# A change to a kernel

A Trainium2 kernel in Tile for eight cores. Each change is traced through the code before it is run; then its result is given, and at the end why.

## The inputs

From the reference program:

~~~python
D_MODEL = 2048
BATCH = 1
SEQ = 256
DEPTH = 1
HEAD_DIM = 128
A_HEADS = 4
MOBA_BLOCK = 256
MOBA_TOPK = 3
MOBA_Q_CHUNK = 64
B_HEADS = 4
FOX_Q_BLOCK = 128
CONV_CH = 512
CONV_WIDTH = 31
D_Q_HEADS = 8
D_KV_HEADS = 2
D_HEAD_DIM = 64
WINDOW = 128
N_BUCKETS = 32
MAX_DISTANCE = 1024
N_BIAS_HEADS = A_HEADS + D_Q_HEADS
N_BRANCHES = 4
D_FF = -(-8 * D_MODEL // (3 * 256)) * 256
RMS_EPS = 1e-6
LN_EPS = 1e-5
A_W = A_HEADS * HEAD_DIM
B_W = B_HEADS * HEAD_DIM
D_QW = D_Q_HEADS * D_HEAD_DIM
D_KVW = D_KV_HEADS * D_HEAD_DIM
IN_SPLITS = (A_W, A_W, A_W, B_W, B_W, B_W, B_HEADS, 2 * CONV_CH, D_QW, D_KVW, D_KVW, N_BRANCHES * D_MODEL)
IN_OFFSETS = tuple(int(v) for v in np.cumsum(IN_SPLITS)[:-1])
IN_W = int(sum(IN_SPLITS))
kernel_name = 'hybrid_gated_moba_fox_conformer_swa'
_drawn_inputs = setup_float32
def setup_float32(seed: int = 0) -> dict:
    key = jax.random.key(0)
    ks = jax.random.split(key, 24)
    d = D_MODEL
    return {
        'x': _normal(ks[0], (BATCH, SEQ, d), 1.0),
        'c': _normal(ks[1], (BATCH, d), 1.0),
        'rel_bias': _normal(ks[2], (N_BUCKETS, N_BIAS_HEADS), 0.5),
        'w_mod': _normal(ks[3], (DEPTH, d, 6 * d), 0.5 * d ** -0.5),
        'b_mod': _normal(ks[4], (DEPTH, 6 * d), 0.02),
        'mix_norm_pre': 1.0 + _normal(ks[5], (DEPTH, d), 0.05),
        'mix_norm_post': 1.0 + _normal(ks[6], (DEPTH, d), 0.05),
        'w_in': _normal(ks[7], (DEPTH, d, IN_W), d ** -0.5),
        'fox_bias': jax.random.uniform(ks[8], (DEPTH, B_HEADS), jnp.float32, minval=1.0, maxval=4.0),
        'conv_w': _normal(ks[9], (DEPTH, CONV_WIDTH, CONV_CH), CONV_WIDTH ** -0.5),
        'conv_b': _normal(ks[10], (DEPTH, CONV_CH), 0.02),
        'conv_ln_g': 1.0 + _normal(ks[11], (DEPTH, CONV_CH), 0.05),
        'conv_ln_b': _normal(ks[12], (DEPTH, CONV_CH), 0.02),
        'sinks': _normal(ks[13], (DEPTH, D_Q_HEADS), 1.0),
        'w_branch_a': _normal(ks[14], (DEPTH, A_W, d), A_W ** -0.5),
        'w_branch_b': _normal(ks[15], (DEPTH, B_W, d), B_W ** -0.5),
        'w_branch_c': _normal(ks[16], (DEPTH, CONV_CH, d), CONV_CH ** -0.5),
        'w_branch_d': _normal(ks[17], (DEPTH, D_QW, d), D_QW ** -0.5),
        'w_out': _normal(ks[18], (DEPTH, d, d), d ** -0.5),
        'ffn_norm_pre': 1.0 + _normal(ks[19], (DEPTH, d), 0.05),
        'ffn_norm_post': 1.0 + _normal(ks[20], (DEPTH, d), 0.05),
        'w_ffn_gate': _normal(ks[21], (DEPTH, d, D_FF), d ** -0.5),
        'w_ffn_up': _normal(ks[22], (DEPTH, d, D_FF), d ** -0.5),
        'w_ffn_down': _normal(ks[23], (DEPTH, D_FF, d), D_FF ** -0.5),
    }
def setup_float32(seed=0):
    import zlib
    import numpy as np
    out = dict(_drawn_inputs(seed))
    spreads = {}
    factors = {'mix_norm_pre': 3.018,
     'mix_norm_post': 3.629,
     'conv_b': 7.81,
     'conv_ln_g': 5.115,
     'conv_ln_b': 27.658,
     'sinks': 22.089,
     'ffn_norm_pre': 2.962,
     'ffn_norm_post': 4.12}
    for name, (base, spread) in spreads.items():
        noise = np.random.default_rng([zlib.crc32(name.encode()), seed]).standard_normal(out[name].shape)
        drawn = base * np.exp(spread * noise) if base else spread * noise
        out[name] = __import__('jax').numpy.asarray(drawn.astype(out[name].dtype))
    for name, factor in factors.items():
        out[name] = (out[name] * factor).astype(out[name].dtype)
    return out
def setup_inputs():
    return {k: jnp.asarray(v).astype(jnp.bfloat16) for k, v in setup_float32(0).items()}
~~~

## The kernel

This version passes the check below. Parts that the changes do not touch are left out, as marked.

~~~python
import math
from concourse import mybir, bass, masks
BF = mybir.dt.bfloat16
F32 = mybir.dt.float32
AF = mybir.ActivationFunctionType
OP = mybir.AluOpType
AX = mybir.AxisListType
ET = mybir.EngineType
AXES = ("core_a", "core_b", "hbm")
G8 = [list(range(8))]
NEG = -1.0e30
D = 2048
FF = 704
OFF_BF = 3072
# ... lines 15 to 23 left out
def input_shard_spec():
    col = (None, None, AXES)
    row = (None, AXES, None)
    return {
        "w_branch_a": col, "w_branch_b": col, "w_branch_c": col, "w_branch_d": col,
        "w_out": row, "w_ffn_gate": col, "w_ffn_up": col, "w_ffn_down": row,
# ... lines 30 to 34 left out
def kernel(tc, ins, outs):
    nc = tc.nc
    out = outs[0]
    V, S, T, P, SP = nc.vector, nc.scalar, nc.tensor, nc.gpsimd, nc.sync
    pid = nc.partition_id()
    grp = pid // 4
    hh = pid % 4
    w_in = ins["w_in"]
    with tc.sbuf_pool(name="sb", bufs=1) as sb, tc.psum_pool(name="ps", bufs=8) as pp, \
# ... lines 44 to 49 left out
        def warm(n):
            w = bank("warm")
            for _ in range(n):
                T.matmul(w[:, 0:256], lhsT=ones[:], rhs=tri[:], start=True, stop=True)
        def wload(out_, in_, depth=4):
            i = SP.dma_start(out=out_, in_=in_, allow_slow_non_contiguous=True)
            if len(chain) >= depth:
                tc.add_manual_dep(i.ins, chain[-depth].name,
                                  mybir.DependencyInfo(mybir.DependencyClass.Sync, mybir.DependencyReason.DATA), reason="depth")
            chain.append(i.ins)
        def hold(ap):
            V.memset(ap, 0.0)
        def exchange(name, dst, src, pats):
            with tc.collective(replica_groups=G8, shared_outs=list(dst), sems=1, stream=name) as cc:
                (r,) = cc.sems
                tot = 0
                for d, s, kw in zip(dst, src, pats):
                    tot += cc.remote_dma_broadcast_einops(d, s, remote_sem=r, **kw)
                cc.wait_inc(r, tot, acquire=list(dst))
        AG = dict(repeat="R p f -> S p R f")
        def modw(sec, q):
            return ins["w_mod"][0, 1024 * q:1024 * q + 1024, bass.ds(pid * 256 + sec * 2048, 256)].rearrange("(c p) f -> p c f", p=128)
        def modw4(sec, q):
            return ins["w_mod"][0, 512 * q:512 * q + 512, bass.ds(pid * 256 + sec * 2048, 256)].rearrange("(c p) f -> p c f", p=128)
        def small(out_, in_):
            SP.dma_start(out=out_, in_=in_, allow_slow_non_contiguous=True)
# ... lines 76 to 79 left out
        foxb = sb.tile([128, 1], BF, name="foxb")
        sink = sb.tile([128, 1], BF, name="sink")
        lnv = sb.tile([128, 2, 4], BF, name="lnv")
        m1 = [sb.tile([128, 8, 512], BF, name=f"m1{i}", tag="m8", bufs=3) for i in range(2)]
        x_sb = sb.tile([128, 2, D], BF, name="x_sb", tag="xA")
        vrow = [(0, "mix_norm_pre"), (2, "mix_norm_post"), (4, "ffn_norm_pre"), (6, "ffn_norm_post")]
        def vload(i, nm):
            small(v1[i:i + 2], ins[nm][0, :].rearrange("(k p) -> k p", p=128))
        wload(x_sb[:, 0], ins["x"][0, 0:128, :])
        small(v0[:], ins["c"][0, :].rearrange("(k p) -> k p", p=128))
        wload(m1[0][:, :, 0:256], modw(0, 0))
        wload(m1[0][:, :, 256:512], modw(1, 0), depth=3)
        vload(*vrow[0])
        small(v1[8:20], ins["b_mod"][0, :].rearrange("(s r) -> s r", s=6)[:, bass.ds(pid * 256, 256)].rearrange("s (k p) -> s k p", p=128))
        wload(x_sb[:, 1], ins["x"][0, 128:256, :], depth=3)
        vload(*vrow[1])
        vload(*vrow[2])
        vload(*vrow[3])
# ... lines 98 to 104 stand in the diff
            if q == 2:
                small(rel[:, :, 0:1], ins["rel_bias"][:, bass.ds(hh, 1)].unsqueeze(0))
# ... lines 107 to 113 stand in the diff
            if q == 1:
                small(sink[:], ins["sinks"][0:1, 0:1].to_broadcast([128, 1]))
# ... lines 116 to 123 stand in the diff
        V.memset(mhalf[:], -0.5)
        ones = sb.tile([128, 128], BF, name="ones")
        V.memset(ones[:], 1.0)
        ones32 = sb.tile([128, 128], F32, name="ones32")
        V.memset(ones32[:], 1.0)
        tri = sb.tile([128, 256], BF, name="tri")
        V.memset(tri[:], -1.0)
        P.affine_select(out=tri[:], in_=tri[:], pattern=[[1, 256]], compare_op=OP.is_ge, fill=0.0, base=0, channel_multiplier=-1)
# ... lines 132 to 135 left out
        V.tensor_copy(out=flb[:], in_=flagt[:, bass.ds(pid, 1)])
        fla = sb.tile([128, 1], F32, name="fla")
        V.tensor_scalar(out=fla[:], in0=flb[:], scalar1=-1.0, scalar2=1.0, op0=OP.mult, op1=OP.add)
# ... lines 139 to 142 left out
        junk1 = sb.tile([128, 1], F32, name="junk1")
        S.activation(out=junk1[:], in_=mhalf[:, 0:1], func=AF.Tanh)
        def mod_cols(psum, n, lhs):
            for k in range(16):
                for b in range(n):
                    T.matmul(psum[:, b:b + 1], lhsT=lhs(k, b), rhs=ca[:, k:k + 1], start=k == 0 and b == 0, stop=k == 15 and b == n - 1)
# ... lines 149 to 151 left out
        xn = sb.tile([128, 2, D], BF, name="xn", tag="xB")
# ... lines 153 to 157 left out
        def mod1_mm(q, sec):
            for k in range(8 * q, 8 * q + 8):
                for b in (2 * sec, 2 * sec + 1):
                    T.matmul(mps[:, b:b + 1], lhsT=m1[q][:, k % 8, 128 * b:128 * b + 128], rhs=ca[:, k:k + 1],
# ... lines 162 to 166 left out
        def norm1_r(h):
            V.tensor_scalar(out=rst[:, h:h + 1], in0=ssq[:, h, 0:1], scalar1=ssq[:, h, 1:2], scalar2=1.0 / D, op0=OP.add, op1=OP.mult)
            V.tensor_scalar(out=rst[:, h:h + 1], in0=rst[:, h:h + 1], scalar1=1e-6, scalar2=None, op0=OP.add)
            P.tensor_tensor(out=rst[:, h:h + 1], in0=rst[:, h:h + 1], in1=mhalf[:, 0:1], op=OP.pow)
            V.tensor_scalar(out=xn[:, h], in0=x_sb[:, h], scalar1=rst[:, h:h + 1], scalar2=None, op0=OP.mult)
        def norm1_t(h):
            for k in range(16):
                T.transpose(tps(k)[:, h * 128:h * 128 + 128], xn[:, h, 128 * k:128 * k + 128], ident[:])
        norm1_sq(0)
        vcp = bank16("vcp")
        T.transpose(vcp[:, 0:16], v0[:], ident[0:16, 0:16])
        vc = sb.tile([128, 36], F32, name="vc")
        V.tensor_copy(out=vc[:, 0:16], in_=vcp[:, 0:16])
        cth = sb.tile([128, 16], F32, name="cth")
        S.activation(out=cth[:], in_=vc[:, 0:16], func=AF.Tanh, scale=0.5)
        ca = sb.tile([128, 16], BF, name="ca")
        ch = sb.tile([128, 16], F32, name="ch")
        V.tensor_scalar(out=ch[:], in0=vc[:, 0:16], scalar1=0.5, scalar2=None, op0=OP.mult)
        V.scalar_tensor_tensor(out=ca[:], in0=cth[:], scalar=1.0, in1=ch[:], op0=OP.add, op1=OP.mult)
        norm1_r(0)
        s16 = sb.tile([128, 16], F32, name="s16")
        V.tensor_reduce(out=s16[:], in_=ident[:].rearrange("p (r t) -> p t r", t=16), axis=AX.X, op=OP.add)
# ... lines 189 to 192 left out
        for u in range(2):
            V.tensor_copy(out=sel[:, u, 16 * u:16 * u + 16], in_=s16[:])
            V.tensor_copy(out=selx[:, u, 16 * u:16 * u + 16], in_=ident[:, bass.ds(pid * 16, 16)])
        selp = sb.tile([128, 64], BF, name="selp")
        V.tensor_copy(out=selp[:], in_=ident[:, bass.ds((pid % 2) * 64, 64)])
        selg = sb.tile([128, 64], BF, name="selg")
        V.tensor_copy(out=selg[:], in_=ident[:, bass.ds(grp * 64, 64)])
# ... lines 200 to 203 left out
        T.transpose(vcp1[:, 0:20], v1[:], ident[0:20, 0:20])
        V.tensor_copy(out=vc[:, 16:36], in_=vcp1[:, 0:20])
# ... lines 206 to 208 left out
        V.tensor_copy(out=mgv[:, 2:4], in_=vc[:, 16:18])
        V.tensor_copy(out=mbv[:, 0:2], in_=vc[:, 24:26])
        V.scalar_tensor_tensor(out=mbv[:, 2:4], in0=vc[:, 26:28], scalar=1.0, in1=vc[:, 16:18], op0=OP.add, op1=OP.mult)
# ... lines 212 to 217 left out
        V.tensor_tensor(out=mcs[:], in0=mps[:, 0:4], in1=mgv[:], op=OP.mult)
        V.tensor_tensor(out=mcs[:], in0=mcs[:], in1=mbv[:], op=OP.add)
        exchange("m", [modc[:]], [mcs[:]], [AG])
        norm1_t(1)
        warm(8)
        hT = sb.tile([128, 16, 256], BF, name="hT", tag="H")
        KO = (0, 10, 1, 11, 2, 3, 12, 4, 5, 13, 6, 14, 7, 8, 15, 9)
        for k in KO:
            R, b = k // 2, k % 2
            if k >= 10:
                S.activation(out=hT[:, k], in_=tps(k), func=AF.Identity, scale=modc[:, R, 2 + b:3 + b], bias=modc[:, R, b:b + 1])
            else:
                V.tensor_scalar(out=hT[:, k], in0=tps(k), scalar1=modc[:, R, 2 + b:3 + b], scalar2=modc[:, R, b:b + 1], op0=OP.mult, op1=OP.add)
# ... lines 231 to 237 stand in the diff
            V.tensor_copy(out=rv[:, k, 255:271], in_=relf[:, k, 0:16])
            for b, st in starts.items():
                if st >= lim or b < 16:
                    continue
                en = min([s for s in starts.values() if s > st] + [lim])
                V.tensor_copy(out=rv[:, k, 255 + st:255 + en], in_=relf[:, k, b:b + 1].to_broadcast([1, en - st]))
        SP.dma_start(out=rvd[:, :].unsqueeze(0), in_=rv[:])
        wg = []
        for q in range(4):
            t = sb.tile([128, 4, 1408], BF, name=f"wg{q}", tag="W4", bufs=4)
            for br in range(4):
                wload(t[:, :, 256 * br:256 * br + 256],
                      w_in[0, 512 * q:512 * q + 512, bass.ds(pid * 256 + OFF_GL + 2048 * br, 256)].rearrange("(c p) f -> p c f", p=128))
            wg.append(t)
            if q == 0:
                for k in range(2):
                    SP.dma_start(out=toep[:, k], in_=bass.AP(rvd, 512 * k + 128, [[1, 128], [1, 256]]))
        wa, wb, wc, wd = [sb.tile([128, 4, 256], BF, name=f"w{n}") for n in "abcd"]
        wload(wa[:], ins["w_branch_a"][0].rearrange("(c p) f -> p c f", p=128))
        wload(wb[:], ins["w_branch_b"][0].rearrange("(c p) f -> p c f", p=128))
        wload(wd[:], ins["w_branch_d"][0].rearrange("(q c) f -> q c f", c=4))
        wload(wc[:], ins["w_branch_c"][0].rearrange("(q c) f -> q c f", c=4))
        wo = sb.tile([128, 2, D], BF, name="wo", tag="wo")
        for u in range(2):
            for q in range(2):
                wload(wo[:, q, 1024 * u:1024 * u + 1024], ins["w_out"][0, 128 * q:128 * q + 128, 1024 * u:1024 * u + 1024])
# ... lines 264 to 292 stand in the diff
        V.tensor_scalar(out=v2c[:], in0=v2p[:, 0:32], scalar1=0.5, scalar2=None, op0=OP.mult)
        cvb = sb.tile([128, 1], F32, name="cvb")
        V.tensor_copy(out=cvb[:], in_=v2p[:, 31:32])
        lnh = sb.tile([128, 8], F32, name="lnh")
        V.tensor_scalar(out=lnh[:], in0=lnv[:].rearrange("p i c -> p (i c)"), scalar1=0.5, scalar2=None, op0=OP.mult)
        dgc = sb.tile([128, 31, 128], BF, name="dgc", tag="dg")
        def diag(a, b):
# ... lines 300 to 308 stand in the diff
        Lh = sb.tile([128, 2, 2, 128], BF, name="Lh")
# ... lines 310 to 316 stand in the diff
            S.activation(out=abs_[:, bass.ds(grp * 4 + (i + 4 - hh) % 4, 1)], in_=p_ab[:, 0:256].unsqueeze(1), func=AF.Copy)
        proj_ab(0)
# ... lines 319 to 325 stand in the diff
        V.scalar_tensor_tensor(out=hp[64:128, 0:158], in0=th[:, 98:256], scalar=1.0, in1=p_ag[0:64, 98:256], op0=OP.add, op1=OP.mult)
# ... lines 327 to 337 stand in the diff
        V.tensor_copy(out=dkT[:], in_=p_dv[0:64, 256:512])
        dvv = sb.tile([128, 2, 64], BF, name="dvv")
        V.tensor_copy(out=dvv[:].rearrange("p h f -> p (h f)"), in_=p_dv[:, 0:128])
# ... lines 341 to 347 stand in the diff
        V.tensor_scalar(out=nsink[:], in0=sink[:], scalar1=-1.0, scalar2=None, op0=OP.mult)
        ident32 = sb.tile([128, 128], F32, name="ident32")
        V.tensor_copy(out=ident32[:], in_=ident[:])
        gsum = sb.tile([128, 8, 16], F32, name="gsum")
        V.tensor_scalar(out=gsum[:], in0=s16[:].unsqueeze(1).to_broadcast([128, 8, 16]), scalar1=1.0 / D, scalar2=None, op0=OP.mult)
        gp = [[bank(f"gp{h}{i}") for i in range(2)] for h in range(2)]
        def gates(h, q, brs=range(4)):
            for br in brs:
                for b in range(2):
                    dst = gp[h][br // 2][:, 256 * (br % 2) + 128 * b:256 * (br % 2) + 128 * b + 128]
                    for k in range(4 * q, 4 * q + 4):
                        T.matmul(dst, lhsT=wg[q][:, k % 4, 256 * br + 128 * b:256 * br + 128 * b + 128], rhs=hT[:, k, 128 * h:128 * h + 128],
# ... lines 360 to 363 left out
        class Att:
            def __init__(s, nm, q, k, vv, tk, is_b, dst, dh, scale):
                s.nm, s.q, s.k, s.vv, s.tk, s.is_b, s.dst, s.dh, s.scale = nm, q, k, vv, tk, is_b, dst, dh, scale
            def scores(s):
                s.sp = sp = bank(s.nm + "s")
                T.matmul(sp[:, 0:128], lhsT=s.q(0), rhs=s.k(0, 128), start=True, stop=not s.is_b)
                if s.is_b:
                    for i in range(2):
                        T.matmul(sp[:, 0:128], lhsT=Lh[:, 0, i], rhs=tri[:, 0:128], start=False, stop=i == 1)
                T.matmul(sp[:, 128:384], lhsT=s.q(1), rhs=s.k(0, 256), start=True, stop=not s.is_b)
                if s.is_b:
                    for i in range(2):
                        T.matmul(sp[:, 128:384], lhsT=Lh[:, 0, i], rhs=tri[:, 0:256], start=False, stop=False)
                    for i in range(2):
                        T.matmul(sp[:, 256:384], lhsT=Lh[:, 1, i], rhs=tri[:, 0:128], start=False, stop=i == 1)
            def softmax(s):
                nm, sp, tk = s.nm, s.sp, s.tk
                ls = sb.tile([128, 384], F32, name=nm + "ls", tag="ls")
                V.scalar_tensor_tensor(out=ls[:, 0:128], in0=sp[:, 0:128], scalar=s.scale, in1=toep[:, tk, 127::-1], op0=OP.mult, op1=OP.add)
                V.scalar_tensor_tensor(out=ls[:, 128:384], in0=sp[:, 128:384], scalar=s.scale, in1=toep[:, tk, ::-1], op0=OP.mult, op1=OP.add)
                nm_ = sb.tile([128, 2], F32, name=nm + "nm")
                V.tensor_reduce(out=nm_[:, 0:1], in_=ls[:, 0:128], axis=AX.X, op=OP.max, negate=True)
                V.tensor_reduce(out=nm_[:, 1:2], in_=ls[:, 128:384], axis=AX.X, op=OP.max, negate=True)
# ... lines 387 to 390 left out
                S.activation(out=pe[:, 0:128], in_=ls[:, 0:128], func=AF.Exp, bias=nm_[:, 0:1], accum_out=rs[:, 0:1])
                S.activation(out=pe[:, 128:384], in_=ls[:, 128:384], func=AF.Exp, bias=nm_[:, 1:2], accum_out=rs[:, 1:2])
                if not s.is_b:
                    es = sb.tile([128, 2], F32, name=nm + "es")
                    S.activation(out=es[:], in_=nm_[:], func=AF.Exp, bias=sink32[:])
                    V.tensor_tensor(out=rs[:], in0=rs[:], in1=es[:], op=OP.add)
# ... lines 397 to 400 left out
            def transpose(s, act=False):
                pt = bank16(s.nm + "pt")
                for i in range(3):
                    T.transpose(pt[:, 128 * i:128 * i + 128], s.pn[:, 128 * i:128 * i + 128], ident[:])
                s.pts = sb.tile([128, 384], BF, name=s.nm + "pts")
                if act:
                    S.activation(out=s.pts[:], in_=pt[:, 0:384], func=AF.Copy)
                else:
                    V.tensor_copy(out=s.pts[:], in_=pt[:, 0:384])
            def pv(s):
                op = bank(s.nm + "o")
                T.matmul(op[0:s.dh, 0:256], lhsT=s.vv[:, 0], rhs=s.pts[:, 0:256], start=True, stop=False)
                T.matmul(op[0:s.dh, 128:256], lhsT=s.vv[:, 1], rhs=s.pts[:, 256:384], start=False, stop=True)
                S.activation(out=s.dst, in_=op[0:s.dh, 0:256], func=AF.Copy)
        jq = grp * 4 + (hh + 1) // 4
        jk = grp * 4 + 1 + hh // 2
        jv = grp * 4 + 3 - (4 - hh) // 4
        vv = sb.tile([128, 2, 128], BF, name="vv")
        att_d = Att("d", lambda h: dqT[:, 128 * h:128 * h + 128], lambda a, b: dkT[:, a:b], dvv, 1, False, d_o[:], 64, 1.0)
        att_b = Att("b", lambda h: abr[:, bass.ds(jq, 1), 128 * h:128 * h + 128], lambda a, b: abr[:, bass.ds(jk, 1), a:b],
                    vv, 0, True, ab_o[:], 128, 1.0 / SQD)
        p_c = bank("p_c")
        for w in range(31):
            T.matmul(p_c[:, 0:128], lhsT=dgc[:, w], rhs=hp[:, w:w + 128], start=w == 0, stop=w == 30)
        S.activation(out=c_o[:, 0:128], in_=p_c[0:64, 0:128], func=AF.Identity, bias=cvb[0:64])
        S.activation(out=c_o[:, 128:256], in_=p_c[64:128, 0:128], func=AF.Identity, bias=cvb[64:128])
        cg = sb.tile([128, 4, 256], BF, name="cg")
        exchange("c", [cg[:]], [c_o[:]], [dict(repeat="R (p c) f -> S (R p) c f", sizes=dict(p=16))])
# ... lines 429 to 433 left out
        for h in range(2):
            T.transpose(vtp[:, 128 * h:128 * h + 128], abr[:, bass.ds(jv, 1), 128 * h:128 * h + 128], ident[:])
        S.activation(out=vv[:].rearrange("p h f -> p (h f)"), in_=vtp[:, 0:256], func=AF.Copy)
# ... lines 437 to 440 left out
        dg = sb.tile([128, 4, 256], BF, name="dg")
        att_d.pv()
        exchange("d", [dg[:]], [d_o[:]], [dict(repeat="R (p c) f -> S (R p) c f", sizes=dict(p=16))])
# ... lines 444 to 456 left out
        V.tensor_scalar(out=st[:], in0=lnp[:, 0:4], scalar1=1.0 / 512, scalar2=None, op0=OP.mult)
        va = sb.tile([128, 2], F32, name="va")
        V.tensor_tensor(out=va[:], in0=st[:, 0:2], in1=st[:, 0:2], op=OP.mult)
        V.tensor_tensor(out=va[:], in0=st[:, 2:4], in1=va[:], op=OP.subtract)
        V.tensor_scalar(out=va[:], in0=va[:], scalar1=0.0, scalar2=1e-5, op0=OP.max, op1=OP.add)
        P.tensor_tensor(out=va[:], in0=va[:], in1=mhalf[:], op=OP.pow)
        nb = sb.tile([128, 2], F32, name="nb")
        V.tensor_tensor(out=nb[:], in0=st[:, 0:2], in1=va[:], op=OP.mult)
# ... lines 465 to 498 left out
        S.activation(out=xo[:].rearrange("p h f -> p (h f)"), in_=xop[:], func=AF.Copy)
# ... lines 500 to 503 left out
        ms = [sb.tile([128, 8, 512], BF, name=f"ms{i}", tag="m8", bufs=3) for i in range(2)]
# ... lines 505 to 508 left out
        for q in range(4):
            t = sb.tile([128, 4, 1408], BF, name=f"wgu{q}", tag="W4", bufs=4)
            SP.dma_start(out=t[:, :, 704:768], in_=ins["w_ffn_up"][0, 512 * q:512 * q + 512, 640:704].rearrange("(c p) f -> p c f", p=128), allow_slow_non_contiguous=True)
            for k in range(4):
                for nm, o, a, n in (("w_ffn_gate", 0, 0, 704), ("w_ffn_up", 768, 0, 640)):
                    wload(t[:, k, o:o + n], ins[nm][0, 512 * q + 128 * k:512 * q + 128 * k + 128, a:a + n], depth=5)
            wgu.append(t)
        h2g = sb.tile([128, 2, 8, 256], BF, name="h2g", tag="m8", bufs=3)
        P.memset(h2g[0:1, 0, 0, 0:1], 0.0)
        mf = sb.tile([128, 16, 256], BF, name="mf", tag="m8", bufs=3)
        wdn = sb.tile([128, 6, D], BF, name="wdn", tag="Q")
        for u in range(2):
            cs = slice(1024 * u, 1024 * u + 1024)
            for i in range(5):
                wload(wdn[:, i, cs], ins["w_ffn_down"][0, 128 * i:128 * i + 128, cs])
            wload(wdn[0:64, 5, cs], ins["w_ffn_down"][0, 640:704, cs])
            if u == 0:
                for q in range(4):
                    wload(mf[:, 4 * q:4 * q + 4], modw4(5, q))
        yT = sb.tile([128, 2, 2, 128], BF, name="yT")
        ysum = [sb.tile([128, 256], F32, name=f"ys{h}", tag="ys", bufs=2) for h in range(2)]
        srcs = [(0, wa, lambda c: abg[:, c]), (1, wb, lambda c: abg[:, 4 + c]), (3, wd, lambda c: dg[:, c]), (2, wc, lambda c: yc[:, c])]
        bps = {}
        def branch(i, h):
            branch_mm(i, h)
            branch_v(i, h)
        def branch_mm(i, h):
            br, w, fn = srcs[i]
            bp = bps[i, h] = bank(f"br{br}{h}")
            for b in range(2):
                for c in range(4):
                    T.matmul(bp[:, 128 * b:128 * b + 128], lhsT=w[:, c, 128 * b:128 * b + 128], rhs=fn(c)[:, 128 * h:128 * h + 128], start=c == 0, stop=c == 3)
        def branch_v(i, h):
            br = srcs[i][0]
            ys = ysum[h]
            bpv = bps[i, h][:, 0:256].rearrange("p (b t) -> p b t", b=2)
            if i == 0:
                V.scalar_tensor_tensor(out=ys[:].rearrange("p (b t) -> p b t", b=2), in0=gt[:, h, br // 2, 256 * (br % 2):256 * (br % 2) + 256].rearrange("p (b t) -> p b t", b=2), scalar=1.0, in1=bpv, op0=OP.add, op1=OP.mult)
            else:
                yt = sb.tile([128, 256], F32, name=f"yt{h}{i}", tag="yt", bufs=2)
                V.scalar_tensor_tensor(out=yt[:].rearrange("p (b t) -> p b t", b=2), in0=gt[:, h, br // 2, 256 * (br % 2):256 * (br % 2) + 256].rearrange("p (b t) -> p b t", b=2), scalar=1.0, in1=bpv, op0=OP.add, op1=OP.mult)
                V.tensor_tensor(out=ys[:] if i < 3 else yT[:, h].rearrange("p b t -> p (b t)"), in0=ys[:], in1=yt[:], op=OP.add)
        part_w = {}
        def project(nm, h, lhs, w, nk, klast, scale, pieces=1, hook=None):
            part, rcv = part_w[nm]
            w512 = 2048 // pieces
            for c in range(4):
# ... lines 556 to 558 left out
                for k in range(nk):
                    kp = klast if k == nk - 1 else 128
                    T.matmul(o[:], lhsT=lhs(k)[0:kp], rhs=w[0:kp, k, 512 * c:512 * c + 512], start=k == 0, stop=k == nk - 1)
                if c % 2 == 0:
                    S.activation(out=part[:, h, 512 * c:512 * c + 512], in_=o[:], func=AF.Copy, scale=scale)
                else:
                    V.tensor_scalar(out=part[:, h, 512 * c:512 * c + 512], in0=o[:], scalar1=scale, scalar2=None, op0=OP.mult)
                if (512 * c + 512) % w512 == 0:
                    cs = slice(512 * c + 512 - w512, 512 * c + 512)
                    exchange(f"{nm}{h}{c}", [rcv[:, h, cs]], [part[:, h, cs]], [dict(rearrange="R (S t) f -> S (R t) f")])
        def reduce_part(nm, h):
            rcv = part_w[nm][1]
            red = bank(f"{nm}red{h}")
            for c in range(4):
                for u in range(2):
                    T.matmul(red[32 * c:32 * c + 32, 0:256], lhsT=sel[:, u], rhs=rcv[:, h, 512 * c + 256 * u:512 * c + 256 * u + 256], start=u == 0, stop=u == 1,
                             tile_position=(0, 32 * c))
            return red
        def gate_bc(nm, w, bcol, gcol, gg):
# ... lines 578 to 580 left out
            V.tensor_tensor(out=gc[:], in0=gps[:, 0:2], in1=vc[:, bcol:bcol + 2], op=OP.add)
            V.tensor_tensor(out=gc[:], in0=gc[:], in1=vc[:, gcol:gcol + 2], op=OP.mult)
            exchange(nm, [gg[:]], [gc[:]], [AG])
            return gg
        def gate_rows(nm, gg):
            gb = sb.tile([128, 2, 8, 16], F32, name=nm + "b", tag="gb")
            for b in range(2):
                V.tensor_copy(out=gb[:, b], in_=gg[:, :, b:b + 1].to_broadcast([128, 8, 16]))
            bp = bank(nm + "bp")
            for b in range(2):
                T.matmul(bp[:, 128 * b:128 * b + 128], lhsT=gb[:, b].rearrange("p c t -> p (c t)"), rhs=ident32[:], start=True, stop=True)
            bc = sb.tile([128, 256], F32, name=nm + "bc")
            S.activation(out=bc[:], in_=bp[:, 0:256], func=AF.Copy)
# ... lines 594 to 596 left out
        ggf = sb.tile([128, 8, 2], F32, name="ggf")
        part_w["o"] = (sb.tile([128, 2, D], BF, name="opart", tag="xA"), sb.tile([128, 2, D], BF, name="orcv", tag="xB"))
        hold(part_w["o"][1][0:1, 0, 0:1])
        for i in range(3):
            branch(i, 0)
        hold(ggm[0:1, 0, 0:1])
        branch(3, 0)
        lnorm_a(1)
        gates(1, 1, (0, 1))
# ... lines 606 to 611 stand in the diff
        hF = sb.tile([128, 2, 16, 128], BF, name="hF", tag="dg")
        h2t = {}
        modf = sb.tile([128, 8, 4], F32, name="modf")
        hold(modf[0:1, 0, 0:1])
        msb = []
        def mod_ffn_mm(a, b):
            if not msb:
                msb.append(bank("msp"))
            for k in range(a, b):
                for j in range(4):
                    T.matmul(msb[0][:, j:j + 1], lhsT=ms[k // 8][:, k % 8, 128 * j:128 * j + 128], rhs=ca[:, k:k + 1], start=k == 0 and j == 0, stop=k == 15 and j == 3)
        def mod_ffn():
# ... lines 624 to 626 left out
            V.tensor_tensor(out=fcs[:, 0:2], in0=msp[:, 0:2], in1=vc[:, 30:32], op=OP.add)
            V.tensor_tensor(out=fct[:], in0=msp[:, 2:4], in1=vc[:, 32:34], op=OP.add)
            V.scalar_tensor_tensor(out=fcs[:, 2:4], in0=fct[:], scalar=1.0, in1=vc[:, 20:22], op0=OP.add, op1=OP.mult)
            exchange("mf", [modf[:]], [fcs[:]], [AG])
        tts = {}
        mst = {}
        def mid(h):
            red = reduce_part("o", h)
            ss = sst[:, h]
            jk = sb.tile([128, 256], BF, name=f"jk{h}", tag="junk", bufs=2)
            jk2 = sb.tile([128, 256], BF, name=f"jk2{h}", tag="junk2")
            tt = sb.tile([128, 256], F32, name=f"tt{h}", tag="tt")
            V.tensor_tensor(out=tt[:], in0=red[:, 0:256], in1=bcm[:], op=OP.mult)
            S.activation(out=jk[:], in_=red[:, 0:256], func=AF.Square, accum_out=ss[:, 0:1])
            S.activation(out=jk[:], in_=tt[:], func=AF.Square, accum_out=ss[:, 1:2])
            V.scalar_tensor_tensor(out=jk2[:], in0=tt[:], scalar=2.0, in1=xo[:, h], op0=OP.mult, op1=OP.mult, accum_out=ss[:, 2:3])
            tts[h] = tt
        def midb(h):
            ss, tt = sst[:, h], tts[h]
            if h == 1:
                hold(h2g[0:1, 1, 0, 0:1])
            tot = bank(f"tot{h}")
            T.matmul(tot[:, 0:4], lhsT=gsum[:].rearrange("p c q -> p (c q)"), rhs=ss, start=True, stop=True)
            ts = sb.tile([128, 4], F32, name=f"ts{h}")
            r1 = sb.tile([128, 1], F32, name=f"r1{h}")
            r2 = sb.tile([128, 1], F32, name=f"r2{h}")
            V.tensor_scalar(out=r1[:], in0=tot[:, 0:1], scalar1=1e-6, scalar2=None, op0=OP.add)
            P.tensor_tensor(out=r1[:], in0=r1[:], in1=mhalf[:, 0:1], op=OP.pow)
            V.tensor_copy(out=ts[:], in_=tot[:, 0:4])
            mst[h] = (ts, r1, r2)
        def midc(h):
            ts, r1, r2 = mst[h]
            V.scalar_tensor_tensor(out=r2[:], in0=ts[:, 1:2], scalar=r1[:], in1=ts[:, 2:3], op0=OP.mult, op1=OP.add)
            V.scalar_tensor_tensor(out=r2[:], in0=r2[:], scalar=r1[:], in1=ts[:, 3:4], op0=OP.mult, op1=OP.add)
            V.tensor_scalar(out=r2[:], in0=r2[:], scalar1=0.0, scalar2=1e-6, op0=OP.max, op1=OP.add)
            P.tensor_tensor(out=r2[:], in0=r2[:], in1=mhalf[:, 0:1], op=OP.pow)
            V.scalar_tensor_tensor(out=x1[:, h], in0=tts[h][:], scalar=r1[:], in1=xo[:, h], op0=OP.mult, op1=OP.add)
# ... lines 664 to 670 stand in the diff
            h2p = bank16(f"h2p{h}")
# ... lines 672 to 678 stand in the diff
        mid(0)
        gates(1, 3, (0, 1))
        S.activation(out=gt[:, 1, 0], in_=gp[1][0][:], func=AF.Tanh, scale=0.5)
        midb(0)
        branch(0, 1)
        midc(0)
        branch(1, 1)
# ... lines 686 to 697 stand in the diff
        def scale_in(h):
            hv = h2g[:, h].rearrange("p r (b c t) -> p c b r t", b=2, c=8)
            for k in range(16):
                c, b = k // 2, k % 2
                dst = hF[:, h, k].rearrange("p (r t) -> p r t", r=8)
                if k % 8 in (0, 3, 6):
                    S.activation(out=dst, in_=hv[:, c, b], func=AF.Identity, scale=modf[:, c, 2 + b:3 + b], bias=modf[:, c, b:b + 1])
                else:
                    V.tensor_scalar(out=dst, in0=hv[:, c, b], scalar1=modf[:, c, 2 + b:3 + b], scalar2=modf[:, c, b:b + 1], op0=OP.mult, op1=OP.add)
        FO = [128 * i for i in range(4)] + [768 + 128 * i for i in range(4)] + [512, 1280, 640]
        fps = [None, None]
        def gate_up(h, q, hook=None):
            if fps[h] is None:
                fps[h] = [bank(f"fp{h}{i}") for i in range(3)]
            for k in range(4):
                if hook:
                    hook(k)
                for blk in range(11):
                    T.matmul(fps[h][blk // 4][:, 128 * (blk % 4):128 * (blk % 4) + 128], lhsT=wgu[q][:, k, FO[blk]:FO[blk] + 128], rhs=hF[:, h, 4 * q + k],
                             start=(q == 0 and k == 0 and blk in (0, 4, 8)), stop=(q == 3 and k == 3 and blk in (3, 7, 10)))
        def swiglu(h, fp):
            ft = sb.tile([128, 4, 128], F32, name=f"ft{h}", tag="t4a")
            ft4 = sb.tile([128, 128], F32, name=f"ft4{h}", tag="ft4")
            ft5 = sb.tile([64, 128], F32, name=f"ft5{h}", tag="ft5")
            S.activation(out=ft[:].rearrange("p b t -> p (b t)"), in_=fp[0][:], func=AF.Tanh, scale=0.5)
            S.activation(out=ft4[:], in_=fp[2][:, 0:128], func=AF.Tanh, scale=0.5)
            S.activation(out=ft5[:], in_=fp[2][0:64, 256:384], func=AF.Tanh, scale=0.5)
            ftf = ft[:].rearrange("p b t -> p (b t)")
            V.scalar_tensor_tensor(out=ftf, in0=ftf, scalar=1.0, in1=fp[0][:], op0=OP.add, op1=OP.mult)
            V.scalar_tensor_tensor(out=actT[:, h, 0:4].rearrange("p b t -> p (b t)"), in0=ftf, scalar=0.5, in1=fp[1][:], op0=OP.mult, op1=OP.mult)
            V.scalar_tensor_tensor(out=ft4[:], in0=ft4[:], scalar=1.0, in1=fp[2][:, 0:128], op0=OP.add, op1=OP.mult)
            V.scalar_tensor_tensor(out=actT[:, h, 4], in0=ft4[:], scalar=0.5, in1=fp[2][:, 128:256], op0=OP.mult, op1=OP.mult)
            V.scalar_tensor_tensor(out=ft5[:], in0=ft5[:], scalar=1.0, in1=fp[2][0:64, 256:384], op0=OP.add, op1=OP.mult)
            V.scalar_tensor_tensor(out=actT[0:64, h, 5], in0=ft5[:], scalar=0.5, in1=fp[2][64:128, 256:384], op0=OP.mult, op1=OP.mult)
# ... lines 732 to 747 stand in the diff
        gate_up(1, 3)
        bcf = gate_rows("gfr", ggf)
        swiglu(1, fps[1])
        project("f", 0, lambda k: actT[:, 0, k], wdn, 6, 128, 1.0)
        og = sb.tile([128, 2, D], BF, name="og", tag="dg")
        fred = {}
        def final_a(h, red):
            ft = sb.tile([128, 256], F32, name=f"fo{h}", tag="ys", bufs=2)
            junk = sb.tile([128, 256], BF, name=f"fj{h}", tag="junk", bufs=2)
# ... lines 757 to 760 left out
        def final_b(h, parts):
            ft, s1 = fred[h]
            tot = bank(f"ftot{h}")
            T.matmul(tot[:, 0:1], lhsT=gsum[:].rearrange("p c q -> p (c q)"), rhs=s1[:], start=True, stop=True)
            r = sb.tile([128, 1], F32, name=f"fr{h}")
            V.tensor_scalar(out=r[:], in0=tot[:, 0:1], scalar1=1e-6, scalar2=None, op0=OP.add)
            P.tensor_tensor(out=r[:], in0=r[:], in1=mhalf[:, 0:1], op=OP.pow)
            ob = sb.tile([128, 256], BF, name=f"ob{h}")
            V.scalar_tensor_tensor(out=ob[:], in0=ft[:], scalar=r[:], in1=x1[:, h], op0=OP.mult, op1=OP.add)
            n = 8 // parts
            for i in range(parts):
                exchange(f"og{h}{i}", [og[:, h, 256 * n * i:256 * n * i + 256 * n].rearrange("p (c f) -> p c f", c=n)], [ob[16 * n * i:16 * n * i + 16 * n]],
                         [dict(repeat="R (c t) f -> S (R t) c f", sizes=dict(t=16))])
# ... lines 774 to 779 left out
        project("f", 1, lambda k: actT[:, 1, k], wdn, 6, 128, 1.0, pieces=2, hook=fhook)
        final_a(1, reduce_part("f", 1))
        final_b(1, 2)
~~~

## The check

Each version is built for the chip and then run in the instruction-level simulator with its race detector on. The run must end, and the outputs must be finite and agree with the reference within bounds. A version can fail by a data race, a semaphore race, a deadlock, NaN or inf, wrong values, a read of memory that it has not written, or a refusal by the build. The simulator fills memory that was never written with NaN and refuses most reads of bytes that still belong to an earlier tile. Tile gives a tile its slot at its first write; tiles of one tag take their slots in the order in which the code first writes them, while other ready work may be reordered; a deadlock over slots is found when the kernel is built. The race detector takes semaphore waits and drains, with what follows from them, as order. Queue order serves between TensorE's matmuls and transposes, except in the row-tile case below; on another engine it does not order a compute instruction's write after an earlier compute instruction's read, whatever the distance. It also counts as data races, when nothing orders them, two engines on one PSUM bank and 32-partition quadrant, reads included; two matmuls from different row tiles of one tiling mode into one bank and quadrant; and two Pool instructions in which different Q7 cores both read or both write the same 16 partitions, the cores being counted from each operand's start partition. A wait on an engine's compute instruction covers its earlier compute instructions. Most reads of SBUF or PSUM bytes last written under another tensor's name are refused, padding included.

## Change 1, to the kernel above

~~~diff
--- before.py
+++ after.py
@@ -98,7 +98,7 @@
         wload(m1[1][:, :, 0:256], modw(0, 1), depth=3)
         wload(m1[1][:, :, 256:512], modw(1, 1), depth=3)
         wq = sb.tile([128, 16, 640], BF, name="wq", tag="Q")
-        wbf = sb.tile([128, 16, 1], BF, name="wbf")
+        wbf = sb.tile([128, 2, 4], BF, name="wbf")
         xoff = pid * 256 + OFF_CU - ((pid + 1) // 8) * 256
         for q in range(4):
             wload(wq[:, 4 * q:4 * q + 4, 0:256], w_in[0, 512 * q:512 * q + 512, bass.ds(xoff, 256)].rearrange("(c p) f -> p c f", p=128), depth=3)
@@ -107,7 +107,7 @@
                 small(rel[:, :, 1:2], ins["rel_bias"][:, bass.ds(pid + 4, 1)].unsqueeze(0))
         small(v2[0:31].rearrange("w (i c) -> w i c", i=2), ins["conv_w"][0].unsqueeze(1).to_broadcast([31, 2, 64]))
         small(v2[31:32].rearrange("w (i c) -> w i c", i=2), ins["conv_b"][0:1, :].unsqueeze(1).to_broadcast([1, 2, 64]))
-        wload(wbf[:], w_in[0, :, bass.ds(hh + OFF_BF, 1)].rearrange("(c p) f -> p c f", p=128))
+        small(wbf[:], w_in[0, bass.ds(pid * 256, 256), OFF_BF:OFF_BF + 4].rearrange("(c p) f -> p c f", p=128))
         small(foxb[:], ins["fox_bias"][0:1, bass.ds(hh, 1)].to_broadcast([128, 1]))
         for q in range(4):
             wload(wq[:, 4 * q:4 * q + 4, 256:640], w_in[0, 512 * q:512 * q + 512, bass.ds(pid * 384, 384)].rearrange("(c p) f -> p c f", p=128), depth=3)
@@ -116,8 +116,8 @@
                 small(lnv[:, 0], ins["conv_ln_g"][0, :].rearrange("(q c) -> q c", c=4))
             if q == 2:
                 small(lnv[:, 1], ins["conv_ln_b"][0, :].rearrange("(q c) -> q c", c=4))
-        rvd = nc.dram_tensor("rvd", [2, 512], F32)
-        toep = sb.tile([128, 2, 256], F32, name="toep", tag="toep")
+        rvd = nc.dram_tensor("rvd", [2, 512], BF)
+        toep = sb.tile([128, 2, 256], BF, name="toep")
         ident = sb.tile([128, 128], BF, name="ident")
         masks.make_identity(nc, ident[:])
         mhalf = sb.tile([128, 2], F32, name="mhalf")
@@ -231,7 +231,7 @@
         relf = sb.tile([1, 2, 32], F32, name="relf")
         V.tensor_copy(out=relf[:], in_=rel[:].rearrange("o b k -> o k b"))
         V.tensor_scalar(out=relf[:, 0], in0=relf[:, 0], scalar1=fla[0:1, :], scalar2=None, op0=OP.mult)
-        rv = sb.tile([1, 2, 512], F32, name="rv", tag="t4a")
+        rv = sb.tile([1, 2, 512], BF, name="rv", tag="t4a")
         P.memset(rv[:], NEG)
         starts = _bucket_starts()
         for k, lim in ((0, 256), (1, 128)):
@@ -264,29 +264,25 @@
         mg = sb.tile([128, 16, 256], BF, name="mg", tag="m8", bufs=3)
         for q in range(4):
             wload(mg[:, 4 * q:4 * q + 4], modw4(2, q))
-        xs = sb.tile([128, 2, 256], BF, name="xs")
+        xs = sb.tile([128, 2, 2, 2, 256], BF, name="xs", tag="wo")
         def proj(dst, o):
             for j, k in enumerate(KO):
-                T.matmul(dst[:, 0:256], lhsT=wq[:, k, o:o + 128], rhs=hT[:, k], start=j == 0, stop=j == 15)
+                T.matmul(dst[:, 0:256], lhsT=wq[:, k, o:o + 128] if isinstance(o, int) else wq[:, k, o], rhs=hT[:, k], start=j == 0, stop=j == 15)
         p_x = [bank("p_x0"), bank("p_x1")]
         zp = bank("zp")
-        proj(p_x[0], 0)
+        proj(p_x[0], bass.ds((pid // 7) * 128, 128))
         for h in range(2):
-            for k in range(16):
-                T.matmul(zp[:, h:h + 1], lhsT=hT[:, k, 128 * h:128 * h + 128], rhs=wbf[:, k], start=k == 0, stop=k == 15)
-        proj(p_x[1], 128)
-        S.activation(out=xs[:, 0], in_=p_x[0][:, 0:256], func=AF.Copy)
-        S.activation(out=xs[:, 1], in_=p_x[1][:, 0:256], func=AF.Copy)
+            for k in range(2):
+                T.matmul(zp[:, 4 * h:4 * h + 4], lhsT=hT[:, bass.ds(pid * 2 + k, 1), 128 * h:128 * h + 128], rhs=wbf[:, k], start=k == 0, stop=k == 1)
+        proj(p_x[1], bass.ds((pid // 7 - pid // 6 + 1) * 128, 128))
+        for b in range(2):
+            for a in range(2):
+                S.activation(out=xs[:, a, b], in_=p_x[b][:, 0:256].unsqueeze(1).to_broadcast([128, 2, 256]), func=AF.Copy)
+        zs = sb.tile([128, 8], F32, name="zs")
+        V.tensor_copy(out=zs[:], in_=zp[:, 0:8])
+        zg = sb.tile([128, 8, 2, 4], F32, name="zg")
+        exchange("z", [zg[:].rearrange("p r h k -> p r (h k)")], [zs[:]], [AG])
         z = sb.tile([128, 2], F32, name="z")
-        V.tensor_scalar(out=z[:], in0=zp[:, 0:2], scalar1=foxb[:], scalar2=None, op0=OP.add)
-        za = sb.tile([128, 2], F32, name="za")
-        V.tensor_scalar(out=za[:], in0=z[:], scalar1=-1.0, scalar2=None, op0=OP.mult)
-        V.tensor_tensor(out=za[:], in0=z[:], in1=za[:], op=OP.min)
-        ez = sb.tile([128, 2], F32, name="ez")
-        S.activation(out=ez[:], in_=za[:], func=AF.Exp)
-        lz = sb.tile([128, 2], F32, name="lz")
-        S.activation(out=lz[:], in_=ez[:], func=AF.Ln, bias=1.0)
-        S.activation(out=junk1[:], in_=mhalf[:, 0:1], func=AF.Tanh)
         v2p = bank16("v2p")
         T.transpose(v2p[:, 0:32], v2[:], ident[0:32, 0:32])
         v2c = sb.tile([128, 32], F32, name="v2c")
@@ -300,9 +296,20 @@
             for w in range(a, b):
                 V.tensor_scalar(out=dgc[:, w], in0=ident[:], scalar1=v2c[:, w:w + 1], scalar2=None, op0=OP.mult)
         diag(0, 6)
-        xg = sb.tile([128, 8, 512], BF, name="xg", tag="xB")
-        exchange("x", [xg[:]], [xs[:].rearrange("p b t -> p (b t)")], [AG])
-        xgv = xg[:].rearrange("p r (b t) -> p (r b) t", b=2)
+        xgv = sb.tile([128, 8, 256], BF, name="xg", tag="xB")
+        exchange("x", [xgv[:]], [xs[:].rearrange("p a b c t -> p (a b c) t")], [dict(rearrange="R p S f -> S p R f")])
+        diag(6, 16)
+        V.tensor_reduce(out=z[:].unsqueeze(2), in_=zg[:, :, :, bass.ds(hh, 1)].rearrange("p r h k -> p h (k r)"), axis=AX.X, op=OP.add)
+        V.tensor_scalar(out=z[:], in0=z[:], scalar1=foxb[:], scalar2=None, op0=OP.add)
+        za = sb.tile([128, 2], F32, name="za")
+        V.tensor_scalar(out=za[:], in0=z[:], scalar1=-1.0, scalar2=None, op0=OP.mult)
+        V.tensor_tensor(out=za[:], in0=z[:], in1=za[:], op=OP.min)
+        ez = sb.tile([128, 2], F32, name="ez")
+        S.activation(out=ez[:], in_=za[:], func=AF.Exp)
+        lz = sb.tile([128, 2], F32, name="lz")
+        S.activation(out=lz[:], in_=ez[:], func=AF.Ln, bias=1.0)
+        S.activation(out=junk1[:], in_=mhalf[:, 0:1], func=AF.Tanh)
+        diag(16, 24)
         lf = sb.tile([128, 2], F32, name="lf")
         V.scalar_tensor_tensor(out=lf[:], in0=z[:], scalar=0.0, in1=lz[:], op0=OP.min, op1=OP.subtract)
         V.tensor_scalar(out=lf[:], in0=lf[:], scalar1=flb[:], scalar2=SQD, op0=OP.mult, op1=OP.mult)
@@ -310,7 +317,6 @@
         for h in range(2):
             V.tensor_scalar(out=Lh[:, h, 0], in0=ones[:], scalar1=lf[:, h:h + 1], scalar2=None, op0=OP.mult)
             V.scalar_tensor_tensor(out=Lh[:, h, 1], in0=ones[:], scalar=lf[:, h:h + 1], in1=Lh[:, h, 0], op0=OP.mult, op1=OP.subtract)
-        diag(6, 22)
         def proj_ab(i):
             p_ab = bank(f"p_ab{i}")
             proj(p_ab, 256 + 128 * i)
@@ -319,7 +325,7 @@
         proj_ab(1)
         p_ag = bank("p_ag")
         for i in range(2):
-            T.matmul(p_ag[0:64, 256 * i:256 * i + 256], lhsT=selp[:], rhs=xgv[:, bass.ds(pid // 2 + 4 * i, 1)], start=True, stop=True)
+            T.matmul(p_ag[0:64, 256 * i:256 * i + 256], lhsT=selp[:], rhs=xgv[:, bass.ds(grp + 2 * i, 1)], start=True, stop=True)
         th = sb.tile([64, 256], F32, name="th", tag="yt", bufs=2)
         S.activation(out=th[:], in_=p_ag[0:64, 256:512], func=AF.Tanh, scale=0.5)
         V.scalar_tensor_tensor(out=hp[0:64, 30:158], in0=th[:, 0:128], scalar=1.0, in1=p_ag[0:64, 0:128], op0=OP.add, op1=OP.mult)
@@ -327,11 +333,11 @@
         abg = sb.tile([128, 8, 256], BF, name="abg")
         hold(abg[0:1, 0, 0:1])
         p_d = bank("p_d")
-        T.matmul(p_d[0:64, 0:256], lhsT=selp[:], rhs=xgv[:, bass.ds(pid // 2 + 8, 1)], start=True, stop=True)
+        T.matmul(p_d[0:64, 0:256], lhsT=selp[:], rhs=xgv[:, bass.ds(grp + 4, 1)], start=True, stop=True)
         p_dv = bank("p_dv")
-        T.matmul(p_dv[0:64, 256:512], lhsT=selg[:], rhs=xgv[:, 12], start=True, stop=True)
+        T.matmul(p_dv[0:64, 256:512], lhsT=selg[:], rhs=xgv[:, 6], start=True, stop=True)
         for h in range(2):
-            T.matmul(p_dv[:, 64 * h:64 * h + 64], lhsT=xgv[:, 13, 128 * h:128 * h + 128], rhs=selg[:], start=True, stop=True)
+            T.matmul(p_dv[:, 64 * h:64 * h + 64], lhsT=xgv[:, 7, 128 * h:128 * h + 128], rhs=selg[:], start=True, stop=True)
         dqT = sb.tile([64, 256], BF, name="dqT")
         dkT = sb.tile([64, 256], BF, name="dkT")
         S.activation(out=dqT[:], in_=p_d[0:64, 0:256], func=AF.Copy, scale=0.125)
@@ -341,7 +347,7 @@
         proj_ab(2)
         abr = sb.tile([128, 8, 256], BF, name="abr")
         exchange("abq", [abr[:]], [abs_[:]], [dict(rearrange="R p S f -> S p R f")])
-        diag(22, 31)
+        diag(24, 31)
         sink32 = sb.tile([128, 1], F32, name="sink32")
         V.tensor_copy(out=sink32[:], in_=sink[:])
         nsink = sb.tile([128, 1], F32, name="nsink")
@@ -606,6 +612,7 @@
         project("o", 0, lambda k: yT[:, 0, k], wo, 2, 128, 0.5)
         gate_bc("gm", mg, 28, 18, ggm)
         lnorm_b(1)
+        V.memset(wdn[64:128, 5], 0.0)
         gates(1, 1, (2, 3))
         gates(1, 2)
         x1 = sb.tile([128, 2, 256], F32, name="x1")
@@ -664,7 +671,7 @@
         def midd(h):
             ts, r1, r2 = mst[h]
             h2 = sb.tile([128, 256], BF, name=f"h2{h}")
-            V.tensor_scalar(out=h2[:], in0=x1[:, h], scalar1=r2[:], scalar2=None, op0=OP.mult)
+            S.activation(out=h2[:], in_=x1[:, h], func=AF.Copy, scale=r2[:])
             h2t[h] = h2
         def mid2(h):
             h2 = h2t[h]
@@ -672,7 +679,7 @@
             for m in range(2):
                 T.transpose(h2p[:, 128 * m:128 * m + 128], h2[:, 128 * m:128 * m + 128], ident[:])
             h2s = sb.tile([128, 256], BF, name=f"h2s{h}")
-            V.tensor_copy(out=h2s[:], in_=h2p[:, 0:256])
+            S.activation(out=h2s[:], in_=h2p[:, 0:256], func=AF.Copy)
             exchange(f"h2{h}", [h2g[:, h]], [h2s[:]], [AG])
         mod_ffn_mm(0, 8)
         bcm = gate_rows("gmr", ggm)
@@ -686,12 +693,14 @@
         midd(0)
         gates(1, 3, (2, 3))
         S.activation(out=gt[:, 1, 1], in_=gp[1][1][:], func=AF.Tanh, scale=0.5)
+        branch_mm(2, 1)
+        branch_mm(3, 1)
+        mid2(0)
         mod_ffn_mm(8, 16)
-        mid2(0)
+        hold(part_w["o"][1][0:1, 1, 0:1])
+        branch_v(2, 1)
+        branch_v(3, 1)
         mod_ffn()
-        hold(part_w["o"][1][0:1, 1, 0:1])
-        branch(2, 1)
-        branch(3, 1)
         project("o", 1, lambda k: yT[:, 1, k], wo, 2, 128, 0.5)
         actT = sb.tile([128, 2, 6, 128], BF, name="actT")
         V.memset(actT[64:128, :, 5], 0.0)
@@ -732,16 +741,15 @@
         def at(k, fn):
             return lambda i: fn() if i == k else None
         scale_in(0)
-        V.memset(wdn[64:128, 5], 0.0)
-        gate_up(0, 0, at(3, lambda: mid(1)))
-        gate_up(0, 1, at(1, lambda: (midb(1), midc(1), midd(1))))
-        gate_up(0, 2, at(0, lambda: mid2(1)))
+        gate_up(0, 0)
+        gate_up(0, 1, at(1, lambda: mid(1)))
+        gate_up(0, 2, at(0, lambda: (midb(1), midc(1), midd(1))))
+        gate_up(0, 3, at(0, lambda: mid2(1)))
         scale_in(1)
-        gate_up(1, 0)
-        gate_up(0, 3)
         swiglu(0, fps[0])
         part_w["f"] = (sb.tile([128, 2, D], BF, name="fpart", tag="xA"), sb.tile([128, 2, D], BF, name="frcv", tag="wo"))
         hold(ggf[0:1, 0, 0:1])
+        gate_up(1, 0)
         gate_up(1, 1)
         gate_up(1, 2)
         gate_bc("gf", mf, 34, 22, ggf)
~~~

### Trace

1. Diff in order.
 - wbf becomes [128,2,4], read from rows at pid*256 and all four fox columns.
 - rvd, toep and rv go from F32 to BF. toep loses its tag; rv keeps "t4a".
 - xs becomes [128,2,2,2,256] BF and takes tag "wo".
 - proj accepts a dynamic slice. The zp matmuls use 2 k-tiles with 4 columns per h. New are zs, zg and exchange "z"; the Ln/Exp chain moves later.
 - xgv is now a [128,8,256] tile of tag "xB", filled by an all-to-all. The diag pieces become 6-16, 16-24 and 24-31.
 - xgv indices become grp+2i, grp+4, 6 and 7.
 - The wdn memset moves up to after lnorm_b(1).
 - h2 and h2s move to ScalarE.
 - branch(2,1) and branch(3,1) split into mm and v parts around mid2(0). mid(1), midb, midc, midd and mid2(1) shift by one gate_up, and gate_up(1,0) moves after swiglu(0).

2. wbf and zp. Core pid reads w_in rows pid*256 to pid*256+255 as two chunks; the stationary side is hT[:, pid*2+k]. For pid 0 these are tiles 0 and 1, for pid 3 tiles 6 and 7, for pid 7 tiles 14 and 15, so rows match tiles. zp columns 0:4 and 4:8 are two groups in one bank. The second `start` comes after the first group has stopped; it clears bits, not data, as the PSUM page of the Trainium skill states, so the first four columns stay.

3. z. zg is [128,8,2,4]: source r, half h, head k. The slice `bass.ds(hh, 1)` with "p r h k -> p h (k r)" leaves 1*8 elements on the innermost axis, and the reduce over X sums the eight cores into z [128,2]. `scalar1=foxb[:]` is then added once, after the sum. zg is written only by exchange "z" and is read after its `cc.wait_inc(r, tot, acquire=list(dst))`. The partial products are complete.

4. toep in BF. rv is memset by Pool, then written by VectorE and stored to rvd at the same dtype, and toep is read by AP `[[1,128],[1,256]]` in elements, offset 512*k+128. The largest index is 512+128+127+255 = 1022, below 1024. The DMA has no cast, so SP may issue it. toep enters softmax as in1 from SBUF beside a PSUM in0, so only one input comes from PSUM. Bias precision drops to bf16, about 0.4 percent of the bias, which is modest in a bf16 kernel.

5. x exchange indices. The destination S takes xs slot S = 4a+2b+c from each R, and slot b holds p_x[b].
 - Core 0 to 5: p_x[0] uses offset 0, and p_x[1] uses 0-0+1, so offset 128.
 - Core 6: p_x[0] is 0; p_x[1] is (0-1+1)*128 = 0.
 - Core 7: p_x[0] is 128; p_x[1] is (1-1+1)*128 = 128. Its xoff is lowered by 256, because (7+1)//8 = 1, so its columns are those of core 6.
 - The old block pid//2+4i is 2r+b with r = grp+2i and b = (pid//2)%2. Core pid receives exactly that b. For pid 5, old block 2 (i=0) is r=1, b=0; new grp = 1, b = (5//2)%2 = 0.
 - Blocks 12 and 13 now come from cores 6 and 7 to everyone: indices 6 and 7. The mapping is right.

6. The copy to xs reads `p_x[b][:, 0:256].unsqueeze(1).to_broadcast([128, 2, 256])` on ScalarE from PSUM and writes 2*256 elements into xs[:, a, b]. Reads of PSUM by ScalarE are legal, and the shapes agree.

7. Slot of xs. The pool is `tc.sbuf_pool(name="sb", bufs=1)`, so tag "wo" has one slot unless a tile says otherwise. Its tiles in the printed code are
 `wo = sb.tile([128, 2, D], BF, name="wo", tag="wo")`,
 `xs = sb.tile([128, 2, 2, 2, 256], BF, name="xs", tag="wo")` and later frcv. None gives bufs.
 Size is no issue: xs needs 2*2*2*256*2 = 4096 bytes, wo 2*2048*2 = 8192.
 Question: which is written first? The loads `wload(wo[:, q, 1024 * u:1024 * u + 1024], ...)` stand in the loop over u and q directly before the mg loads and before the xs line. The first write of xs is the Copy after p_x[0] and p_x[1], later still. Tiles of one tag are first written in code order, so wo takes the slot and xs must wait for wo's release.

8. When is wo released? After all its readers: `project("o", 0, lambda k: yT[:, 0, k], wo, ...)` and `project("o", 1, lambda k: yT[:, 1, k], wo, ...)`. What do those need?
 - yT[:, h] is written by branch_v with i == 3, whose bps comes from `srcs[3] = (2, wc, lambda c: yc[:, c])`, added to ys, which also carries branch i == 2 over dg.
 - dg is received by exchange "d" from d_o, made by att_d from dqT, dkT and dvv.
 - dqT comes from p_d, whose matmul has `rhs=xgv[:, bass.ds(grp + 4, 1)]`.
 - xgv is the destination of exchange "x", whose source is xs.
 So xs waits for wo's slot, wo's last reader waits for yT, yT waits for dg, dg waits for xgv, and xgv waits for xs. Could the scheduler swap the two first writes, since the xs copies may be ready early? The order within a tag is fixed by the code, so no. Could wo be released between? Its readers are traced after the xs copies, and each hangs on xs. The cycle is closed within each core's program and does not depend on timing.

9. wdn memset. wdn has tag "Q" after wq; its first write is the loads, which wait for the last proj_ab. The memset now precedes project("f") by more, and covers partitions 64-127 of block 5, disjoint from `wdn[0:64, 5, cs]`. No trouble here.

10. Branch split. bps keeps `bps[2,1]` and `bps[3,1]` live across mid2(0) and mod_ffn_mm, which opens "msp"; with 8 PSUM banks and part of the bank code left out, no total can be formed. gt[:, 1, 1] is written before branch_v. h2 uses `scale=r2[:]`, an SBUF [128,1] pointer, which ScalarE takes. gate_up(0, 3) now precedes scale_in(1); swiglu(0, fps[0]) still follows all four quarters.

11. Weighing: the arithmetic and routing of the new exchanges hold. The single-slot tag shared by wo and xs, with wo written first and freed only by work that needs xs, gives a wait cycle on every schedule. It should appear when the kernel is built, before any value or race is examined. The forecast is a deadlock over slots.

Verdict before the run: it deadlocks (chance of passing: 4 in 100).

### Result

The version deadlocked.

~~~text
concourse.bass_interp.DeadlockException: Deadlock detected!
Tile dg_793 (needed by I-799, InstRemoteDMABroadcastHostgenTriggerAnt from kernel.py::63) is waiting for a slot of tag 'dg' (without tag= or offset=, a tile's tag is its name) of pool 'sb' (bufs=1); all of that tag's slots are held by dgc_498.
Tile xs_437 (needed by I-477, InstActivation from kernel.py::280) is waiting for a slot of tag 'wo' of pool 'sb' (bufs=1); all of that tag's slots are held by wo_427.
Tile h2g_1025 (needed by I-1026, InstMemset from kernel.py::523) is waiting for a slot of tag 'm8' of pool 'sb' (bufs=3); all of that tag's slots are held by mg_432, ms0_975, ms1_976.
Tile wgu0_985 (needed by I-986, InstDMACopy from kernel.py::517) is waiting for a slot of tag 'W4' of pool 'sb' (bufs=4); all of that tag's slots are held by wg0_397, wg1_404, wg2_409, wg3_414.
If the tiles on a line above must be live at the same time, raise bufs= for their tag or give some of them another tag.
Core 0, ins I-478, InstActivation from kernel.py::280 deadlocked waiting for instruction I-477, InstActivation from kernel.py::280 to start in instruction I-478
Core 0, ins I-479, InstActivation from kernel.py::280 deadlocked waiting for instruction I-478, InstActivation from kernel.py::280 to start in instruction I-479
Core 0, ins I-509, InstRemoteDMABroadcastHostgenTriggerAnt from kernel.py::67 deadlocked waiting for instruction I-477, InstActivation from kernel.py::280 to complete in instruction I-509
Core 0, ins I-509, InstRemoteDMABroadcastHostgenTriggerAnt from kernel.py::67 deadlocked waiting for instruction I-479, InstActivation from kernel.py::280 to complete in instruction I-509
Core 0, ins I-510, InstRemoteWaitInc from kernel.py::68 deadlocked waiting for instruction I-509, InstRemoteDMABroadcastHostgenTriggerAnt from kernel.py::67 to complete in instruction I-510
[cut]
~~~

## Trying a fix

Steps 7 and 8 found this fault: xs_437, needed by I-477, waits for the only slot of tag 'wo', held by wo_427. A repair can give xs a slot whose earlier holder needs nothing from xs; under "t4a", rv ends with its store to rvd.

~~~diff
--- before.py
+++ after.py
@@ -265,5 +265,5 @@
         for q in range(4):
             wload(mg[:, 4 * q:4 * q + 4], modw4(2, q))
-        xs = sb.tile([128, 2, 2, 2, 256], BF, name="xs", tag="wo")
+        xs = sb.tile([128, 2, 2, 2, 256], BF, name="xs", tag="t4a")
         def proj(dst, o):
             for j, k in enumerate(KO):
~~~

The store of rv to rvd depends on no xs byte, so the slot frees before the Copy needs it; ft in swiglu comes long after the send. Space holds: xs takes 4096 bytes, what rv took in F32 in the passing version. Risks are a left-out tile under "t4a" and faults hidden until now, such as the dynamic slices, the reduce over zg or the moved branches. They weigh lightly. Chance of passing: 82 in 100.

The patched version passed the check.

The run confirms that `xs` under "t4a" closes no wait cycle and that the rest of the change passes, though the patched version was not run on a chip. The patch cures the fault for the check. It gives up the sharing with `wo`, and the `xs` copies now wait for the store of `rv`. Dropping `tag=` is another place to mend, its space untested. The forecast had to guess at left-out tiles of "t4a".

## Why change 1 failed

The pool's `bufs=1` gives a tag one slot unless a tile says otherwise, and tiles of one tag take it in the order in which the code first writes them. A later tile can have it only if no use of the earlier one needs anything from the later tile. Here the four `wload` calls into `wo` stand above the copies into `xs`, and `project("o", ...)` reads `wo` last. Before the change `xs` had no `tag=`, so its tag was its own name and its slot was its own.

On a chip. The build stops while the instructions are being ordered, so no program exists and nothing reaches a chip.

The trace in hindsight. The forecast was right, and steps 7 and 8 decide it. The index sum of step 4 holds, but its "Bias precision drops to bf16, about 0.4 percent of the bias" is false: `setup_inputs` already gives `rel_bias` in bf16, and `relf` is a copy of it with only row 0 multiplied by the flag `fla`, so row 1 loses nothing, and neither does row 0 if the flag is 0 or 1. Rounding to bf16 would in any case change a value by at most about 0.2 percent. Step 10 is loose where it has `mod_ffn_mm` open "msp": the call in that span is `mod_ffn_mm(8, 16)`, and the earlier `mod_ffn_mm(0, 8)` had opened the bank. Neither slip touches the forecast. Step 10 left the PSUM bank total open because the bank code is left out. Apart from the tag of `xs`, the patched version keeps the lines of steps 2 to 6, 9 and 10, which settles those doubts for the check.

To carry over. When a change gives an early tile the tag of a one-slot tile, check which of the two is first written in code order, and whether any use of the holder depends on the waiting tile's data.
